# A change to a kernel

A Trainium2 kernel in raw Bass. Each change is traced through the code before it is run; then its result is given, and at the end why.

## The inputs

From the reference program:

~~~python
D_MODEL = 1024
BATCH = 1
SEQ = 256
DEPTH = 2
POOL_WINDOWS = (2, 4, 8, 16)
POOL_GROUP = 128
POOL_WIDTH = POOL_GROUP * len(POOL_WINDOWS)
ATTN_HEADS = 8
HEAD_DIM = 64
ATTN_WIDTH = ATTN_HEADS * HEAD_DIM
MOBA_BLOCK = 256
MOBA_TOPK = 3
Q_CHUNK = 64
RNN_BLOCKS = 10
RNN_BLOCK = 128
RNN_WIDTH = RNN_BLOCKS * RNN_BLOCK
RNN_CONV = 4
RG_C = 8.0
D_FF = 2816
FFN_CONV = 3
EPS = 1e-6
NEG_INF = -1e30
N_EVEN = (DEPTH + 1) // 2
N_ODD = DEPTH // 2
PLE_DIM = 256
Q_BLOCK = 128
MLA_HEADS = 8
MLA_Q_RANK = 256
MLA_KV_RANK = 128
MLA_NOPE = 64
MLA_ROPE = 32
MLA_V = 64
ROPE_THETA = 10000.0
DIFF_HEADS = 4
DIFF_QK = 64
DIFF_V = 128
WIN_HEADS = 8
WIN_KV_HEADS = 2
WIN_GROUP = WIN_HEADS // WIN_KV_HEADS
WIN_HEAD_DIM = 64
WINDOW = 128
N_ALIBI = DIFF_HEADS + WIN_HEADS
N_BRANCH = 3
BRANCH_WIDTH = 512
CONV_WIDTH = 3
IN_COLS = sum(IN_SPLITS)
_drawn_inputs = setup_inputs
def setup_inputs(seed=0):
    out = dict(first_inputs(seed))
    for name, value in second_inputs(seed + 1).items():
        if name != "x":
            out[name + "_2"] = value
    return out
def setup_inputs(seed=0):
    import zlib
    import numpy as np
    out = dict(_drawn_inputs(seed))
    spreads = {}
    factors = {'pa_q_gain': 4.505,
     'pa_k_gain': 4.939,
     'rg_b_a': 8.0,
     'rg_b_x': 8.0,
     'ffn_conv_b': 3.988,
     'g_q_lora_2': 8.0,
     'g_kv_lora_2': 8.0,
     'g_mla_q_2': 8.0,
     'g_mla_k_2': 8.0,
     'g_diff_q_2': 3.311,
     'g_diff_k_2': 3.445,
     'lam_q1_2': 9.197,
     'lam_q2_2': 8.0,
     'lam_k2_2': 5.05,
     'g_diff_out_2': 3.131,
     'g_win_q_2': 8.0,
     'g_win_k_2': 8.0,
     'conv_b_2': 5.702,
     'g_ple_2': 2.692,
     'g_ple_in_2': 7.198}
    for name, (base, spread) in spreads.items():
        noise = np.random.default_rng([zlib.crc32(name.encode()), seed]).standard_normal(out[name].shape)
        drawn = base * np.exp(spread * noise) if base else spread * noise
        out[name] = jnp.asarray(drawn.astype(out[name].dtype))
    for name, factor in factors.items():
        out[name] = (out[name] * factor).astype(out[name].dtype)
    return out
~~~

## The kernel

This version passes the check below. Parts that the changes do not touch are left out, as marked.

~~~python
from contextlib import ExitStack
import concourse.bass as bass
from concourse import mybir
ALU = mybir.AluOpType
ACT = mybir.ActivationFunctionType
AX = mybir.AxisListType
F32 = mybir.dt.float32
F32R = mybir.dt.float32r
I32 = mybir.dt.int32
P = 128
S = 256
D = 1024
# ... lines 13 to 30 left out
RG_ORDER = ("g0", "x0", "g1", "x1", "g2", "x2", "g3", "o0", "x3", "o1", "x4", "g4", "o2", "o3", "o4")
RG_STORED = ("g0", "x0", "g1", "x1", "o0", "g2", "x2", "o1", "g3", "x3", "o2", "g4", "x4", "o3", "o4")
RG_FILL = ("g1", "g2", "g3", "o1", "g4")
# ... lines 34 to 37 left out
def unit_bases():
    at, out = 0, {}
    for st in STAGES:
        out[st] = at
        at += UNITS[kind(st)]
    return out, at
CONSTS = [("ident", P), ("ones", P), ("perm", P), ("pick", 32), ("rpick", 32), ("kpick", 16), ("spread", 8 * P),
# ... lines 45 to 52 left out
def columns(table):
    at, out = 0, {}
    for name, w in table:
        out[name] = (at, w)
        at += w
    return out, at
def build(nc, W, XT, CON, CON0, VEC, PW, RW, PE_T, POSR, POSC, LAM, OUT, stages=STAGES):
# ... lines 60 to 63 left out
    with ExitStack() as ctx:
# ... lines 65 to 88 left out
        qk = sb("qk", [P, 25, S])
# ... lines 90 to 125 left out
        names = """con_in gain_in vec_in pos_in pa_in pool_in rg_in pe_in out_done
# ... lines 127 to 135 left out
            rgelu rtx xcv rmm rsig rth rm rsb rgy ryhi ry_ready
# ... lines 137 to 139 left out
        sems = {n: sem(n) for n in names}
# ... lines 141 to 159 left out
        B = {s: base[s] - first for s in used}
# ... lines 161 to 291 left out
        def _(sp):
# ... lines 293 to 303 left out
            at, of = con_at["spread"][0], con_from["spread"][0]
            rat, rof = con_at["rspread"][0], con_from["rspread"][0]
            for n in range(NRAW, N_UNITS):
                sp.wait_ge(sems["lo_done"], n - NRAW + 1)
                sp.dma_start(raw[:, n % NRAW], W[stored(n)]).then_inc(raw_in[n % NRAW], 16)
                if n == NRAW:
                    for g in range(4):
                        rows = slice(32 * g, 32 * g + 32)
                        sp.dma_start(con[rows, at:at + 2 * P], CON[0:32, of:of + 2 * P]).then_inc(sems["spread_in"], 16)
# ... lines 313 to 331 left out
        def _(act):
# ... lines 333 to 339 left out
            def after(n, i=None):
                if i is None:
                    while state["split"] <= min(n + 3, N_UNITS - 1):
                        split(state["split"])
                        state["split"] += 1
                else:
                    split(n + 3, i)
# ... lines 347 to 515 left out
                if p >= 2:
                    act.wait_ge(sems["w_used"], ub + 25 + p - 1)
                    after(ub + 25 + p - 2)
                nc.scalar.activation(y_hi[:, p % 2].rearrange("p a n -> p (a n)"), ot_tiles(s, p), ACT.Copy)\
                    .then_inc(sems["bhi"], 1)
            def attention(s, fillers):
                n = PLAN[kind(s)]["maps"]
                for i in range(n + 1):
                    if kind(s) == "hy" and i == n - 2:
                        branch_input(s, 0)
                        branch_input(s, 1)
                    early = i % 2 == 1 and i < n and not att_maps(s)[i]["dist"]
                    if early:
                        softmax(s, i)
                    if i:
                        for u in uses(s, i - 1):
                            turn(s, u)
                    if i < n and not early:
                        softmax(s, i)
                    if i in fillers:
                        after(fillers[i])
                    if kind(s) == "hy" and i == 9:
                        act.wait_ge(sems["od_ss"], hys.index(s) + 1)
                        nc.scalar.activation(odr[:], odss[:], ACT.Sqrt, bias=eps, scale=1.0 / 128)\
                            .then_inc(sems["od_root"], 1)
                for u in uses(s, n):
                    turn(s, u)
            def to_h(s, src, j):
                nc.scalar.activation(pair(h_hi, j), pair(src, j), ACT.Copy).then_inc(sems["h2hi"], 1)
            def pa(s):
                ub = B[s]
                norm(s)
                for e in range(4):
                    after(ub + e)
                    evacuate(s, e, pair(qk, e), set_slot(s, e))
                set_root(s, 0, 64, 4)
                for e in (4, 5):
                    after(ub + e)
                    token_values(s, e, 512 * (e - 4)).then_inc(sems["in_ev"], 1)
                attention(s, {1: ub + 6, 3: ub + 7})
                act.wait_ge(sems["vec_in"], 16)
                for j in range(2):
                    act.wait_ge(sems["pm_done"], j + 1)
                    for t in range(2):
                        last = nc.scalar.activation(hf[:, 2 * j + t], bank[j][:, t * S:(t + 1) * S], ACT.Copy,
                                                    scale=v_("pool_scale", 2 * j + t))
                    last.then_inc(sems["psc"], 1)
                    act.wait_ge(sems["psc"], j + 1)
                    to_h(s, hf, j)
                for p in range(2):
                    act.wait_ge(sems["pt_ev"], use_no(s, ("pair", p)) + 1)
                    to_h(s, hf, 2 + p)
                for n in range(8, 11):
                    after(ub + n)
            def rg_constants():
                link(nc.scalar.activation(rgt[:, 0], lamr, ACT.Abs))
                nc.scalar.activation(rgt[:, 1], rgt[:, 0], ACT.Exp, scale=-1.0).then_inc(sems["rgc_act"], 1)
                act.wait_ge(sems["rgc_act"], 1)
                nc.scalar.activation(rgt[:, 2], rgt[:, 1], ACT.Ln, bias=1.0).then_inc(sems["rgc_act"], 1)
            def rg(s):
                norm(s)
                c0 = scaled_before(s)
                at = lambda u: B[s] + RG_ORDER.index(u)
                def scaled(u):
                    act.wait_ge(sems["scaled"], c0 + RG_SCALED.index(u) + 1)
                def gelu(k):
                    scaled(f"g{k}")
                    g = pair(qk, (1, 11)[k % 2])
                    nc.scalar.activation(g, g, ACT.Gelu_apprx_tanh).then_inc(sems["rgelu"], 1)
                def branch(k):
                    scaled(f"x{k}")
                    for t in range(2):
                        last = nc.scalar.activation(qk[:, t], bank[5][:, t * S:(t + 1) * S], ACT.Identity,
                                                    bias=v_("rgv", 16 * k + 8 * t + 4), scale=v_("rgv", 16 * k + 8 * t + 3))
                    last.then_inc(sems["rtx"], 1)
                after(at("g0"))
                gelu(0)
                branch(0)
                after(at("x0"))
                act.wait_ge(sems["rgc_ready"], 1)
# ... lines 596 to 601 stand in the diff
                    for t in range(2):
                        last = nc.scalar.activation(qk[:, 6 + t], bank[7][:, t * S:(t + 1) * S], ACT.Tanh, bias=hb(t, 6),
                                                    scale=0.5)
                    last.then_inc(sems["rsig"], 1)
                    act.wait_ge(sems["rsig"], k + 1)
                    for t in range(2):
                        nc.scalar.activation(qk[:, 10 + t], qk[:, 4 + t], ACT.Exp, scale=col(cneg, t), bias=col(cneg, t))
                    for t in range(2):
# ... lines 610 to 622 stand in the diff
                    else:
                        gelu(k)
                        after(at("o3"))
            def hy(s):
                L, ub, c = hys.index(s), B[s], s[-1]
                norm(s)
                after(ub)
                evacuate(s, 0, ot[:, 0], pair(sq, 0))
                after(ub + 1)
                evacuate(s, 1, ot[:, 1], pair(sq, 1))
                for e in (2, 3, 4, 5):
                    after(ub + e)
                    if e == 2:
                        act.wait_ge(sems["cst_done"], 2 * L + 2)
                        for j, (dim, w) in enumerate(((256, 0), (128, 1))):
                            nc.scalar.activation(crs[:, j], bank[6][:, j * S:(j + 1) * S], ACT.Sqrt, bias=eps,
                                                 scale=1.0 / dim).then_inc(sems["crms"], 1)
                    evacuate(s, e, pair(qk, e - 2), set_slot(s, e - 2))
                act.wait_ge(sems["cf_done"], L + 1)
                nc.scalar.activation(y_hi[:, 0].rearrange("p a n -> p (a n)"), ot[:, 0], ACT.Copy)
                nc.scalar.activation(y_hi[:, 1, 0], ot[:, 1, 0:S], ACT.Copy).then_inc(sems["chi"], 1)
                sqs = lambda k: set_slot(s, k)
                after(ub + 6)
                evacuate(s, 6, qk[:, 8:10].rearrange("p a n -> p (a n)"), sqs(4))
                set_root(s, 0, 64, 4)
                evacuate(s, 7, qk[:, 13:15].rearrange("p a n -> p (a n)"), sqs(5))
                evacuate(s, 8, qk[:, 15:17].rearrange("p a n -> p (a n)"), sqs(6))
                after(ub + 7)
                evacuate(s, 9, qk[:, 17:19].rearrange("p a n -> p (a n)"), sqs(7))
                evacuate(s, 10, qk[:, 19:21].rearrange("p a n -> p (a n)"), sqs(8))
                evacuate(s, 11, qk[:, 21:23].rearrange("p a n -> p (a n)"), sqs(9))
                krs = sqs(10)
                nc.scalar.activation(krs[:, 0:S], cq[:, 3], ACT.Square).then_inc(sems["krsq"], 1)
                evacuate(s, 12, val[:, 1024:1536])
                evacuate(s, 13, val[:, 1536:2048])
                after(ub + 8)
                set_root(s, 1, 96, 11)
                after(ub + 9)
                evacuate(s, 14, qk[:, 10:12].rearrange("p a n -> p (a n)"), sqs(11))
                after(ub + 10)
                act.wait_ge(sems["scaled"], scale_no(s, 15))
                token_values(s, 15, 2048, S, 128)
                b = bank[(total(s, "groups") + 15) % 2]
                nc.scalar.activation(qk[:, 12], b[:, 0:S], ACT.Copy)
                nc.scalar.activation(sqs(12)[:, 0:S], b[:, 0:S], ACT.Square).then_inc(sems["in_ev"], 1)
                after(ub + 11)
                token_values(s, 16, 0).then_inc(sems["in_ev"], 1)
                set_root(s, 2, 64, 13)
                token_values(s, 17, 512).then_inc(sems["in_ev"], 1)
                after(ub + 12)
                attention(s, {2 * j + 1: ub + 13 + j for j in range(12)})
                act.dma_start(val[:, 0:512], PE_T[int(c)]).then_inc(sems["pe_in"], 16)
                act.wait_ge(sems["in_ev"], total(s, "groups") + 30)
                for b in range(3):
                    g = wide[:, 8 * b:8 * b + 8].rearrange("p a n -> p (a n)")
                    nc.scalar.activation(g, g, ACT.Sigmoid).then_inc(sems["sig_done"], 1)
                    if b:
                        branch_input(s, b + 1)
                branch_input(s, 4)
                branch_input(s, 5)
                after(ub + 29)
                for j in range(4):
                    act.wait_ge(sems["mg_up"], 4 * L + j + 1)
                    to_h(s, sq, j)
                after(ub + 30)
                act.wait_ge(sems["pe_in"], 16 * (L + 1))
                nc.scalar.activation(y_hi[:, 1].rearrange("p a n -> p (a n)"), val[:, 0:512], ACT.Copy).then_inc(sems["pehi"], 1)
                for n in range(31, 34):
                    after(ub + n)
            def ple(s):
                L, ub = ples.index(s), B[s]
                norm(s)
                after(ub + 1)
                i = used.index(s) + 1
                for b in range(4):
                    act.wait_ge(sems["scaled"], scaled_before(s) + b + 1)
                    nc.scalar.activation(pair(wide, 8 + b), bank[b][:], ACT.Sigmoid).then_inc(sems["ple_ev"], 1)
                    if i < len(used):
                        if b == 2:
                            act.wait_ge(sems["w_used"], ub + 4)
# ... lines 703 to 727 left out
        def _(dve):
# ... lines 729 to 735 left out
            def after(n, i=None):
                if i is None:
                    while state["split"] <= min(n + 3, N_UNITS - 1):
                        split(state["split"])
                        state["split"] += 1
                else:
                    split(n + 3, i)
# ... lines 743 to 805 left out
            def ffn(s):
# ... lines 807 to 810 left out
                def conv(t, tap, sh, s0, i):
                    o = vec_at[cols][0] + 4 * (nt * s0 + t) + tap
                    w = vec[:, o:o + 1] if i is None else vec[:, bass.ds(i * (8 * nt) + o, 1)]
                    z = ff_banks(s0)[t // 2]
                    a = (t % 2) * S
                    dst = T[:, t, max(sh, 0):S + min(sh, 0)]
                    src = z[:, a + max(-sh, 0):a + S - max(sh, 0)]
                    return V.scalar_tensor_tensor(out=dst, in0=src, scalar=w, in1=dst, op0=ALU.mult, op1=ALU.add)
                taps = ((1, 1), (0, 2)) if causal else ((0, 1), (2, -1))
                def step(s0, i=None):
# ... lines 821 to 830 left out
                    conv(0, *taps[0], s0, i)
                    link(conv(1, *taps[0], s0, i))
                    conv(0, *taps[1], s0, i)
                    conv(1, *taps[1], s0, i).then_inc(sems["cvu" if causal else "cvg"], 1)
# ... lines 835 to 840 left out
                    if causal:
                        dve.wait_ge(sems["tg"], cdone(1))
                        conv(2, *taps[0], s0, i)
                        link(conv(3, *taps[0], s0, i))
                        conv(2, *taps[1], s0, i)
                        conv(3, *taps[1], s0, i).then_inc(sems["cvg"], 1)
# ... lines 847 to 1017 left out
                    scale_group(s, e)
                    after(ub + e)
                dve.wait_ge(sems["vec_in"], 16)
                for name, w, dim in [("pa_gain", 4, 64)] + [(f"{n}{L}", w, dim) for L in range(2) for n, w, dim in (
                        ("g_diff", 4, 64), ("g_win", 4, 64), ("g_mla", 6, 96))]:
                    last = V.tensor_scalar(v_(name, 0, w), v_(name, 0, w), dim ** -0.5, None, ALU.mult)
                link(last)
                set_scale(s, 0)
                for k in range(4):
                    head_norm(s, k, (2 * k, 2 * k + 1), (v_("pa_gain", 2 * k), v_("pa_gain", 2 * k + 1)))
                after(ub + 5)
                dve.wait_ge(sems["pa_in"], 16)
                attention(s, {1: (ub + 6, 6, pool_u[:, 0:2, 8:8 + S]), 3: (ub + 7, 7, pool_u[:, 2:4, 8:8 + S])})
                for n in range(8, 11):
                    after(ub + n)
                update(s, 0)
            def rg_constants():
                dve.wait_ge(sems["rgc_act"], 2)
                e, ln, u, msk, t = rgt[:, 1], rgt[:, 2], rgt[:, 3], rgt[:, 4], rgt[:, 5]
                link(V.tensor_scalar(u, e, 1.0, -1.0, ALU.add, ALU.add))
                link(V.tensor_scalar(msk, u, 0.0, None, ALU.is_equal))
                link(V.tensor_tensor(u, u, msk, ALU.add))
                link(V.tensor_tensor(ln, ln, msk, ALU.add))
                link(V.reciprocal(u, u))
                link(V.tensor_tensor(ln, ln, u, ALU.mult))
                link(V.tensor_tensor(ln, ln, e, ALU.mult))
                link(V.tensor_scalar(t, lamr, -1.0, 0.0, ALU.mult, ALU.max))
                link(V.tensor_tensor(t, t, ln, ALU.add))
                V.tensor_scalar(cpos, t, 4.0, None, ALU.mult)
                V.tensor_scalar(rgh, v_("rgv", 0, 16 * RG_STEPS), 0.5, None, ALU.mult)
                V.tensor_scalar(cneg, t, -4.0, None, ALU.mult).then_inc(sems["rgc_ready"], 1)
            def rg(s):
                norm(s)
                at = lambda u: B[s] + RG_ORDER.index(u)
                def gate(k):
                    dve.wait_ge(sems["w_used"], at(f"g{k}") + 1)
                    g = qk[:, 2:4] if k % 2 == 0 else qk[:, 22:24]
                    V.tensor_tensor(g, bank[4][:].rearrange("p (a n) -> p a n", a=2),
                                    rinv.unsqueeze(1).broadcast_to([P, 2, S]), ALU.mult).then_inc(sems["scaled"], 1)
                def branch(k):
                    dve.wait_ge(sems["w_used"], at(f"x{k}") + 1)
                    scale(bank[5])
                def conv(k):
                    dve.wait_ge(sems["rtx"], k + 1)
                    for sh in (1, 2, 3):
                        for t in range(2):
                            dst = qk[:, t, sh:S]
                            last = V.scalar_tensor_tensor(out=dst, in0=bank[5][:, t * S:(t + 1) * S - sh],
                                                          scalar=v_("rgv", 16 * k + 8 * t + 3 - sh), in1=dst, op0=ALU.mult,
                                                          op1=ALU.add)
                        if sh < 3:
                            link(last)
                    last.then_inc(sems["xcv"], 1)
                def gates(k):
                    dve.wait_ge(sems["rsig"], k + 1)
                    link(V.scalar_tensor_tensor(out=pair(qk, 8), in0=pair(qk, 3), scalar=1.0, in1=pair(qk, 0), op0=ALU.add,
                                                op1=ALU.mult))
                    dve.wait_ge(sems["rth"], k + 1)
                    link(V.tensor_tensor(pair(qk, 6), pair(qk, 5), pair(qk, 5), ALU.mult))
                    V.scalar_tensor_tensor(out=pair(qk, 6), in0=pair(qk, 6), scalar=1.0, in1=pair(qk, 4),
                                           op0=ALU.add, op1=ALU.mult).then_inc(sems["rm"], 1)
                def scan(k):
                    dve.wait_ge(sems["rsb"], k + 1)
                    link(V.tensor_tensor(pair(qk, 8), pair(qk, 8), pair(qk, 7), ALU.mult))
                    for t in range(2):
                        last = V.tensor_tensor_scan(qk[:, 18 + t], qk[:, 10 + t], qk[:, 16 + t], 0.0, ALU.mult, ALU.add)
                    link(last)
                def out(k):
                    dve.wait_ge(sems["rgelu"], k + 1)
                    if k:
                        dve.wait_ge(sems["ry_ready"], k)
                    V.tensor_tensor(pair(qk, 10), pair(qk, 9), pair(qk, (1, 11)[k % 2]), ALU.mult).then_inc(sems["rgy"], 1)
                    dve.wait_ge(sems["rgy"], k + 1)
                    if k >= 2:
                        dve.wait_ge(sems["w_used"], at(f"o{k - 2}") + 1)
                    V.tensor_copy(pair(y_hi[:, k % 2], 0), pair(qk, 10)).then_inc(sems["ryhi"], 1)
                gate(0)
                after(at("g0"))
                branch(0)
                conv(0)
# ... lines 1098 to 1105 stand in the diff
                        after(at("o0"))
                        branch(k + 1)
# ... lines 1108 to 1115 stand in the diff
                        scan(k)
                        out(k)
                        after(at("o3"))
                    if k + 1 < RG_STEPS:
                        after(at(f"x{k + 1}"))
                update(s, 0)
            def rotate(dst, n, src_bank, rope):
                dve.wait_ge(sems["rope_mm"], rope + 1)
                tmp = lg[:, 0, 0:n * S].rearrange("p (a n) -> p a n", a=n)
                src = src_bank[:, 0:n * S].rearrange("p (a n) -> p a n", a=n)
                C = geo[:, 2].unsqueeze(1).broadcast_to([P, n, S])
                Z = geo[:, 3].unsqueeze(1).broadcast_to([P, n, S])
                V.tensor_tensor(tmp, src, Z, ALU.mult)
                link(V.tensor_tensor(dst, dst, C, ALU.mult))
                return V.tensor_tensor(dst, dst, tmp, ALU.add)
            def hy(s):
                L, ub, c = hys.index(s), B[s], s[-1]
                norm(s)
                scale_group(s, 0)
                V.tensor_scalar(nsink, v_(f"sink{c}", 0, 8), -1.0, None, ALU.mult)
                after(ub)
                scale_group(s, 1)
                after(ub + 1)
                for e in range(2, 7):
                    scale_group(s, e)
                    after(ub + e)
                    if e in (2, 3):
                        j, tiles = ((0, (0, 1)), (1, (2,)))[e - 2]
                        dve.wait_ge(sems["crms"], 2 * L + j + 1)
                        link(V.reciprocal(crs[:, j], crs[:, j]))
                        for t in tiles:
                            last = V.scalar_tensor_tensor(out=cq[:, t], in0=cq[:, t],
                                                          scalar=v_(f"g_cq{c}", t) if j == 0 else v_(f"g_ckv{c}"),
                                                          in1=crs[:, j], op0=ALU.mult, op1=ALU.mult)
                        if j:
                            last.then_inc(sems["cf_done"], 1)
                            V.tensor_scalar(crs[:, 2], cq[:, 3], v_(f"g_krope{c}"), None, ALU.mult)\
                                .then_inc(sems["kro_done"], 1)
                set_scale(s, 0)
                for k in range(4):
                    head_norm(s, k, (2 * k, 2 * k + 1), (v_(f"g_diff{c}", 2 * k), v_(f"g_diff{c}", 2 * k + 1)))
                after(ub + 7)
                dve.wait_ge(sems["kro_done"], 2 * L + 1)
                rotate(crs[:, 2:3], 1, bank[7], 2 * L).then_inc(sems["kro_done"], 1)
                after(ub + 8)
                set_scale(s, 1)
                scale_group(s, 14)
                after(ub + 9)
                gm = lambda t: v_(f"g_mla{c}", t)
                head_norm(s, 4, (17, 18), (gm(4), gm(5)))
                head_norm(s, 5, (13, 14), (gm(0), gm(1)))
                head_norm(s, 6, (15, 16), (gm(2), gm(3)))
                head_norm(s, 7, (19, 20), (gm(6), gm(7)))
                scale_group(s, 15)
                after(ub + 10)
                head_norm(s, 8, (21, 22), (gm(8), gm(9)))
                dve.wait_ge(sems["bc_done"], total(s, "pairs") + 10)
                dve.wait_ge(sems["kro_done"], 2 * L + 2)
                V.tensor_tensor(qk[:, 23:25], crs[:, 2:3].broadcast_to([P, 2, S]),
                                spread_bank(s, 9)[:].rearrange("p (a n) -> p a n", a=2), ALU.mult)\
                    .then_inc(sems["qk_done"], 1)
                rotate(qk[:, 17:19], 2, bank[7], 2 * L + 1).then_inc(sems["rope_done"], 1)
                set_scale(s, 2)
                after(ub + 11)
                gw = lambda t: v_(f"g_win{c}", t)
                head_norm(s, 10, (8, 9), (gw(0), gw(1)))
                head_norm(s, 11, (10, 11), (gw(2), gw(3)))
                head_norm(s, 12, (12,), (gw(4),))
                attention(s, {2 * j + 1: (ub + 13 + j, 18 + j, wide[:, 2 * j:2 * j + 2]) for j in range(12)})
                for b in range(3):
                    dve.wait_ge(sems["sig_done"], 3 * L + b + 1)
                    after(ub + 25 + 2 * b)
                    for j in range(4):
                        acc_ready(dve, s, b, j)
                        g = pair(wide, 4 * b + j)
                        V.tensor_tensor(g if b else pair(sq, j), g, bank[j][:], ALU.mult).then_inc(sems["br_up"], 1)
                        if b:
                            dve.wait_ge(sems["br_up"], 12 * L + 4 * b + j + 1)
                            last = V.tensor_tensor(pair(sq, j), pair(sq, j), g, ALU.add)
                            if b == 2:
# ... lines 1196 to 1226 left out
        def _(pool):
# ... lines 1228 to 1258 left out
            at = lambda name, j, w: con[:, con_at[name][0] + j:con_at[name][0] + j + w]
            link(G.memset(con[:, con_at["heads"][0]:con_at["spread"][0]], 0.0))
            pool.wait_ge(sems["pick_in"], 16)
            G.tensor_copy(at("heads", 2, 2), picks[:, 14:16])
            G.tensor_copy(at("rope", 0, 4), picks[:, 36:40])
            G.tensor_copy(at("krope", 0, 4), picks[:, 72:76]).then_inc(sems["picked"], 1)
# ... lines 1265 to 1293 left out
        def _(pe):
# ... lines 1295 to 1578 left out
            def rg(s):
                rw = wide[:, 0:10].rearrange("p a n -> p (a n)")
                c0 = scaled_before(s)
                at = lambda u: B[s] + RG_ORDER.index(u)
                def columns(u, b):
                    unit(at(u))
                    column_tile(at(u), 0, bank[b][:, 0:S])
                    column_tile(at(u), 1, bank[b][:, S:2 * S]).then_inc(sems["w_used"], 1)
# ... lines 1587 to 1593 left out
                def branch(k):
                    if k:
                        pe.wait_ge(sems["xcv"], k)
                    columns(f"x{k}", 5)
# ... lines 1598 to 1602 left out
                        pe.wait_ge(sems["rsig"], k)
# ... lines 1604 to 1607 left out
                def second(k):
                    pe.wait_ge(sems["ry_ready"], k + 1)
                    onto(s, 0, at(f"o{k}"), y_parts(k % 2), k == 0, k == RG_STEPS - 1)
                gate(0)
                branch(0)
                gate(1)
                gates(0)
                branch(1)
                gate(2)
                gates(1)
                branch(2)
# ... lines 1619 to 1621 left out
                branch(3)
                second(1)
                gates(3)
                branch(4)
# ... lines 1626 to 1732 left out
def const_table():
    import numpy as np
    at, width = columns(CONSTS)
    c = np.zeros((P, width), np.float32)
    def put(name, a):
        o, w = at[name]
# ... lines 1739 to 1898 left out
~~~

## The check

Each version is built for the chip and then run in the instruction-level simulator with its race detector on. The run must end, and the outputs must be finite and agree with the reference within bounds. A version can fail by a data race, a semaphore race, a deadlock, NaN or inf, wrong values, a read of memory that it has not written, or a refusal by the build. The simulator fills memory that was never written with NaN and refuses most reads of bytes that still belong to an earlier tile. The race detector takes semaphore waits and drains, with what follows from them, as order. Queue order serves between TensorE's matmuls and transposes, except in the row-tile case below; on another engine it does not order a compute instruction's write after an earlier compute instruction's read, whatever the distance. It also counts as data races, when nothing orders them, two engines on one PSUM bank and 32-partition quadrant, reads included; two matmuls from different row tiles of one tiling mode into one bank and quadrant; and two Pool instructions in which different Q7 cores both read or both write the same 16 partitions, the cores being counted from each operand's start partition. A wait on an engine's compute instruction covers its earlier compute instructions. Most reads of SBUF or PSUM bytes last written under another tensor's name are refused, padding included.

## Change 1, to the kernel above

~~~diff
--- before.py
+++ after.py
@@ -596,6 +596,7 @@
                 for k in range(RG_STEPS):
                     hb = lambda t, c: rgh[:, 16 * k + 8 * t + c:16 * k + 8 * t + c + 1]
                     col = lambda v, t: v[:, 2 * k + t:2 * k + t + 1]
+                    after(at(RG_FILL[k]))
                     act.wait_ge(sems["rmm"], k + 1)
                     for t in range(2):
                         nc.scalar.activation(qk[:, 4 + t], bank[6][:, t * S:(t + 1) * S], ACT.Tanh, bias=hb(t, 5), scale=0.5)
@@ -610,13 +611,14 @@
                         last = nc.scalar.activation(qk[:, 8 + t], qk[:, 4 + t], ACT.Tanh, scale=col(cpos, t),
                                                     bias=col(cpos, t))
                     last.then_inc(sems["rth"], 1)
-                    after(at(RG_FILL[k]))
+                    if k in (0, 1, 3):
+                        branch(k + 1)
                     act.wait_ge(sems["rm"], k + 1)
                     nc.scalar.activation(pair(qk, 7), pair(qk, 6), ACT.Sqrt, scale=0.25).then_inc(sems["rsb"], 1)
                     if k == 2:
                         after(at("o0"))
+                        branch(k + 1)
                     if k + 1 < RG_STEPS:
-                        branch(k + 1)
                         if k < 3:
                             gelu(k + 1)
                         after(at(f"x{k + 1}"))
@@ -1098,8 +1100,8 @@
                 after(at("x0"))
                 gate(1)
                 for k in range(RG_STEPS):
+                    after(at(RG_FILL[k]))
                     gates(k)
-                    after(at(RG_FILL[k]))
                     if k == 2:
                         scan(k)
                         out(k)
@@ -1108,8 +1110,8 @@
                         conv(k + 1)
                     elif k + 1 < RG_STEPS:
                         branch(k + 1)
+                        conv(k + 1)
                         scan(k)
-                        conv(k + 1)
                         out(k)
                         gate((2, 3, None, 4)[k])
                     else:
~~~

### Trace

1. The diff, in order.
 - ACT, start of loop: `after(at(RG_FILL[k]))` moves ahead of the `rmm` wait. It touches `w_used` and the weight splits.
 - ACT, after `rth`: for k = 0, 1, 3 `branch(k + 1)` moves ahead of the `rm` wait. For k = 2 it stays after `after(at("o0"))`. It reads bank 5 and writes qk[:, 0:2].
 - DVE, start of loop: `after(at(RG_FILL[k]))` moves ahead of `gates(k)`.
 - DVE, k = 0, 1, 3: `conv(k + 1)` moves ahead of `scan(k)`. It touches qk[:, 0:2], bank 5 and `xcv`.

2. Indices. pair(qk, j) covers tiles 2j and 2j+1: pair 0 is 0:2, pair 3 is 6:8, pair 5 is 10:12, pair 7 is 14:16, pair 8 is 16:18, pair 9 is 18:20. RG_ORDER positions: g1 = 2, x1 = 3, g2 = 4, x2 = 5, g3 = 6, o0 = 7, x3 = 8, o1 = 9, x4 = 10, g4 = 11.

3. Can the earlier `after` stall for ever? PE issues gate(1) before gates(0), gate(2) before gates(1), and second(1) before gates(3). So units g1, g2 and o1 are consumed before `rmm` 1, 2 and 4. second(1) needs `ry_ready` 2, which comes from DVE out(1) in trip 1. For g3, the unit order x2, g3, o0, x3 puts gate(3) before second(0) and branch(3); its exact line is left out. For k = 4, g4 follows branch(4); nothing printed makes it depend on later ACT work.

4. Does the moved ACT branch close a cycle? Trip 0: ACT raises `rsig` 1 and `rth` 1, then waits for x1 to be scaled. DVE gates(0) needs only `rsig` 1 and `rth` 1, then branch(1) needs `w_used` of x1. PE branch(1) needs `xcv` 1. ACT then raises `rtx` 2, conv(1) runs, ACT takes `rm` 1 and raises `rsb` 1, and scan(0) proceeds. Trips 1 and 3 have the same shape. Trip 2 keeps scan and out first, with `rsb` 3 raised before ACT's branch(3). No cycle.

5. Is overwriting qk[:, 0:2] before the `rm` wait safe? gates(0) reads pair 0 on DVE. ACT branch(1) waits for the `scaled` increment of DVE branch(1), issued after gates(0), and a wait on an instruction covers its earlier ones. PE's use of the branch tiles precedes `rmm` 1, already taken. The order of `scaled` increments is unchanged: x1, g2, x2, g3, x3, x4, g4.

6. What did the old position of conv supply? Its last instruction raises `xcv`. Previously DVE ran scan(0), then conv(1), so `xcv` 2 covered scan(0). PE's gates(1) consumes the conv output and leads to `rmm` 2, hence ACT's trip 1 was behind scan(0). Now `xcv` 2 rises before scan(0).

7. Which tiles does scan(0) use that ACT rewrites in trip 1? `V.tensor_tensor_scan(qk[:, 18 + t], qk[:, 10 + t], qk[:, 16 + t], ...)` reads tiles 10 and 11. ACT trip 1 writes them: `activation(qk[:, 10 + t], qk[:, 4 + t], ACT.Exp, ...)`.

8. Waits on ACT between `rsb` 1 and that Exp: gelu(1) waits on scaled g1, issued before the DVE loop; after(x1) concerns unit 3; after(g2) concerns unit 4; then `rmm` 2; then ACT's own `rsig` 2. PE gate(2) can need bank 4 released by the scaling of g1, not by DVE's gate(2), which follows out(0). PE gates(1) shows `rsig` 1, and its data come from conv(1). None covers scan(0). The remaining gates lines and the split body are left out.

9. Trip 2 repeats it: scan(1) reads tiles 10:12 after `xcv` 3, while ACT's Exp follows `rmm` 3. Scaled g2 covers only out(0). Trip 2 into trip 3 is sound, because scan(2) precedes conv(3). Scan(3) against the trip 4 Exp is exposed as well, as far as printed.

10. Do the other scan operands fail too? Tiles 14:16 are rewritten by Sqrt only after `rm` k+2, which follows scan(k) on DVE. Tiles 16:18 and 18:20 are written by DVE itself, behind `link(last)`. Those close.

11. Weighing: the deadlock and qk[:, 0:2] suspicions close. The engines run independently and synchronise only through semaphores, as the Trainium skill's architecture overview says, so DVE's scan(0) read and ACT's trip 1 Exp write on tiles 10:12 stand unordered. This is forecast as a race detector report, ahead of any value comparison, with the unseen split and gates waits as residual doubt.

Verdict before the run: it fails with a data race (chance of passing: 14 in 100).

### Result

The version failed with a data race.

~~~text
RaceCondition: Single-core race (core 0)
WRITE(qk) without proper synchronization with prior op READ(qk) which is DVE instruction #295, but this WRITE is only synchronized with DVE instructions through #293.
Prior Instruction I-3410 : DVE TensorScalarPtr wait:S[dve_chain]>=55 out=[dt.float32@qk_set+4608:[[6400, 128], [1, 256]]] in=[dt.float32@qk_set+2560:[[6400, 128], [1, 256]], 0, dt.float32@qk_set+4096:[[6400, 128], [1, 256]]] op0=AluOpType.mult reverse0=False op1=AluOpType.add reverse1=False apply_transpose=False is_tensor_scalar_addr=False is_scalar_tensor_tensor=True is_tensor_tensor_scan=True negate_second_output=False 
Current Instruction I-1083 : ACT Activation wait:S[rsig]>=2 out=[dt.float32@qk_set+2560:[[6400, 128], [1, 256]]] in=[dt.float32@qk_set+1024:[[6400, 128], [1, 256]], dt.float32@geo_set+76:[[1024, 128], [1, 1]], dt.float32@geo_set+76:[[1024, 128], [1, 1]], 0] func=ActivationFunctionType.Exp 
~~~

## Trying a fix

Steps 6 to 8 found this: offset 2560 is tile 10, read by scan(0) as DVE #295 and rewritten by the Exp behind `rsig` 2; #293 fits conv(1)'s last instruction. The Exp needs its own wait on work behind scan(k - 1): `rgy` k supplies it and keeps conv early.

~~~diff
--- before.py
+++ after.py
@@ -606,4 +606,6 @@
                     last.then_inc(sems["rsig"], 1)
                     act.wait_ge(sems["rsig"], k + 1)
+                    if k:
+                        act.wait_ge(sems["rgy"], k)
                     for t in range(2):
                         nc.scalar.activation(qk[:, 10 + t], qk[:, 4 + t], ACT.Exp, scale=col(cneg, t), bias=col(cneg, t))
~~~

`rgy` k comes from out(k - 1), behind both scans, so every later Exp is ordered. No cycle shows: out(k - 1) precedes gates(k) on DVE, and its `rgelu` k was raised in an earlier trip. The increments are ordered among themselves, since DVE waits on each. The risk left is the unprinted producer of `ry_ready`, or another race in left-out lines hidden by this one; both look small. Chance of passing: 86 in 100.

The patched version passed the check.

The run confirms that the added wait removes the race with conv still early; the patched version was not run on a chip. It cures the fault. The Exp now also waits for out(k - 1)'s product, which is past the scan, and gives up that overlap. The forecast has `rgelu` k "raised in an earlier trip"; for k = 1 it comes from `gelu(0)`, before the loop. No other printed place needs mending.

## Why change 1 failed

The deciding rule is that engines run in parallel and are ordered only by semaphores, as the Trainium skill's architecture overview says. Before the change scan(k) preceded `conv(k + 1)` on DVE, so the `xcv` increment carried the scan's reads with it to PE and then to ACT. A chip is exposed too: the Exp could replace decay values while scan(0) still reads them. That is not run.

The trace in hindsight. The forecast was right. Steps 6 to 8 decided it. The message settles step 8's doubt for trip 1: the left-out gates and split lines add no wait that covers the scan. Steps 3 and 5 lean partly on left-out PE lines; the patched version shows that the moved calls, with the added wait, neither hang nor race. Step 9's exposures, scan(1) against the trip 2 Exp and scan(3) against the trip 4 Exp, are not in the message; the added wait covers both with `rgy` 2 and 4.

To carry over. When a signalling instruction is moved ahead of a reader on its engine, list the tiles that reader uses and check that each engine started by the signal, directly or through another engine, has another wait covering the read before it overwrites them.
